# A change to a kernel

A Trainium2 kernel in raw Bass. Each change is traced through the code before it is run; then its result is given, and at the end why.

## The inputs

From the reference program:

~~~python
D_MODEL = 1024
BATCH = 1
SEQ = 512
DEPTH = 2
GRID_W = 64
CTX_LEN = 256
N_MIXERS = 2
HEAD_DIM = 64
N_Q_HEADS = D_MODEL // HEAD_DIM
N_KV_HEADS = N_Q_HEADS // 4
GQA_GROUP = N_Q_HEADS // N_KV_HEADS
Q_DIM = N_Q_HEADS * HEAD_DIM
KV_DIM = N_KV_HEADS * HEAD_DIM
WINDOW = 128
ATTN_BLOCK = 128
ROPE_THETA = 10000.0
ROPE_AXIS_DIM = HEAD_DIM // 2
CONV_WIDTH = 3
D_FF_DENSE = 2816
N_EXPERTS = 8
TOP_K = 2
D_FF_EXPERT = 3584
MOE_BLOCK = 128
LN_EPS = 1e-5
MASK_VALUE = -1e30
DEEPNORM_ALPHA = (2 * DEPTH) ** 0.25
DEEPNORM_BETA = (8 * DEPTH) ** -0.25
N_ATTN_LAYERS = (DEPTH + N_MIXERS - 1) // N_MIXERS
N_CONV_LAYERS = DEPTH // N_MIXERS
N_DENSE_LAYERS = (DEPTH + 1) // 2
N_MOE_LAYERS = DEPTH // 2
kernel_name = 'hybrid_window_gqa_shortconv_moe_dit'
_drawn_inputs = setup_inputs
def setup_inputs(seed: int = 0) -> dict:
    key = jax.random.key(seed)
    ks = jax.random.split(key, 22)
    D = D_MODEL
    def nrm(k, shape, scale):
        return jax.random.normal(k, shape, jnp.float32) * scale
    return {
        'x': nrm(ks[0], (BATCH, SEQ, D), 1.0),
        'c': nrm(ks[1], (BATCH, D), 1.0),
        'ctx': nrm(ks[2], (BATCH, CTX_LEN, D), 1.0),
        'c_ctx': nrm(ks[3], (D,), 1.0),
        'w_mod': nrm(ks[4], (DEPTH, D, 6 * D), 0.5 * D ** -0.5),
        'b_mod': nrm(ks[5], (DEPTH, 6 * D), 0.01),
        'ln_g': 1.0 + nrm(ks[6], (DEPTH, 2, D), 0.02),
        'ln_b': nrm(ks[7], (DEPTH, 2, D), 0.02),
        'attn_w_qkv': nrm(ks[8], (N_ATTN_LAYERS, D, Q_DIM + 2 * KV_DIM), D ** -0.5),
        'attn_w_o': nrm(ks[9], (N_ATTN_LAYERS, Q_DIM, D), Q_DIM ** -0.5 * DEEPNORM_BETA),
        'attn_sink': nrm(ks[10], (N_ATTN_LAYERS, N_Q_HEADS), 0.5),
        'conv_w_in': nrm(ks[11], (N_CONV_LAYERS, D, 3 * D), D ** -0.5),
        'conv_w': nrm(ks[12], (N_CONV_LAYERS, CONV_WIDTH, D), CONV_WIDTH ** -0.5),
        'conv_w_out': nrm(ks[13], (N_CONV_LAYERS, D, D), D ** -0.5 * DEEPNORM_BETA),
        'ffn_w1': nrm(ks[14], (N_DENSE_LAYERS, D, D_FF_DENSE), D ** -0.5),
        'ffn_w3': nrm(ks[15], (N_DENSE_LAYERS, D, D_FF_DENSE), D ** -0.5),
        'ffn_w2': nrm(ks[16], (N_DENSE_LAYERS, D_FF_DENSE, D), D_FF_DENSE ** -0.5 * DEEPNORM_BETA),
        'moe_router': nrm(ks[17], (N_MOE_LAYERS, D, N_EXPERTS), D ** -0.5),
        'moe_w1': nrm(ks[18], (N_MOE_LAYERS, N_EXPERTS, D, D_FF_EXPERT), D ** -0.5),
        'moe_w3': nrm(ks[19], (N_MOE_LAYERS, N_EXPERTS, D, D_FF_EXPERT), D ** -0.5),
        'moe_w2': nrm(ks[20], (N_MOE_LAYERS, N_EXPERTS, D_FF_EXPERT, D), D_FF_EXPERT ** -0.5 * DEEPNORM_BETA),
    }
def setup_inputs(seed=0):
    import zlib
    import numpy as np
    out = dict(_drawn_inputs(seed))
    spreads = {}
    factors = {'ctx': 6.689, 'c_ctx': 3.238, 'b_mod': 6.411, 'attn_sink': 64.0}
    for name, (base, spread) in spreads.items():
        noise = np.random.default_rng([zlib.crc32(name.encode()), seed]).standard_normal(out[name].shape)
        drawn = base * np.exp(spread * noise) if base else spread * noise
        out[name] = __import__('jax').numpy.asarray(drawn.astype(out[name].dtype))
    for name, factor in factors.items():
        out[name] = (out[name] * factor).astype(out[name].dtype)
    return out
~~~

## The kernel

This version passes the check below. Parts that the changes do not touch are left out, as marked.

~~~python
from contextlib import ExitStack, contextmanager
import concourse.bass as bass
from concourse import mybir
F32 = mybir.dt.float32
F32R = mybir.dt.float32r
I32 = mybir.dt.int32
U32 = mybir.dt.uint32
ALU = mybir.AluOpType
ACT = mybir.ActivationFunctionType
AX = mybir.AxisListType
P = 128
D = 1024
KD = D // P
T = 512
CTX = 256
HD = 64
NH = 16
NKV = 4
FF = 2816
NE = 8
FE = 3584
UNIT = 2048
BLK = 128
NBLK = T // BLK
WIN = 3 * BLK
NKEY = CTX + WIN
FF_PARTS = (8, 6, 8)
GROUPS = FE // 512
# ... lines 29 to 34 stand in the diff
MASKED = -1e30
DOWN6 = ([0, 1], [2, 3, 4], [5, 6, 7])
NPAIR = NBLK * NH // 2
# ... lines 38 to 44 left out
MOD_A = 8
MOD_E = 12
MOD_B = 4
# ... lines 48 to 57 left out
N_RC = 272
class Turns:
    def __init__(self):
        self.at, self.levels = {}, []
    def n(self, key):
        v = self.at.get(key, 0) + 1
        self.at[key] = v
        for i, per in self.levels:
            if per.get(key):
                v = i * per[key] + v
        return v
    def skip(self, key, k):
        self.at[key] = self.at.get(key, 0) + k
# ... lines 71 to 74 left out
    def loop(self, eng, count, per, start=0):
        before = dict(self.at)
        with eng.Fori(start, start + count) if isinstance(count, int) else eng.Fori(0, count) as i:
            self.levels.append((i - start if start else i, per))
            yield i
            self.levels.pop()
        for key in set(per) | set(self.at):
            did = self.at.get(key, 0) - before.get(key, 0)
            assert did == per.get(key, 0), (key, did, per.get(key, 0))
            if isinstance(count, int):
                self.at[key] = before.get(key, 0) + count * did
def program(nc, small, xT_in, ctxT_in, rope, maskin, rconst, lnrow, w_mod, w_pre, w_moe, out):
    with ExitStack() as ctx:
        def sem(name):
            return ctx.enter_context(nc.semaphore(name))
        base = 16512
        limit = 229344
        cur = [base]
        def put(name, shape, dt, at=None):
            size = 4
            for s in shape[1:]:
                size *= s
            off = cur[0] if at is None else at
            t = nc.alloc_sbuf_tensor_at(name, shape, dt, offset=off)
            if at is None:
                cur[0] += size
                assert cur[0] <= limit, (name, cur[0])
            else:
                assert at + size <= limit, (name, at + size)
            return t
        RAW = [put(f"raw{i}", [P, UNIT], F32) for i in range(4)]
# ... lines 106 to 109 left out
        o_xz = cur[0]
        XZ = put("xz", [P, KD, T], F32)
        o_ah = cur[0]
        AH = put("ah", [P, KD, T], F32R)
        o_al = cur[0]
        AL = put("al", [P, KD, T], F32R)
        SMALL = put("small", [P, N_SM], F32)
        MOD = put("mod", [P, 2, 2 * 48], F32)
# ... lines 118 to 123 stand in the diff
        LSUM = put("lsum", [P, NH], F32)
        ES = put("es", [P, NH], F32)
        RS = put("rs", [P, NH], F32)
        NSINK = put("nsink", [P, NH], F32)
        CWG = put("cwg", [P, 3, 2], F32)
        cur[0] = (cur[0] + 63) // 64 * 64
        r2 = cur[0]
        Q = put("q", [P, KD, T], F32, r2)
        CX = put("cx", [P, KD, CTX], F32, r2)
# ... lines 133 to 164 left out
        assert r2 + 47104 + 28672 <= limit and r2 + 45152 <= o
        HF = put("hf", [P, KD, T], F32, o_ah)
        HT = put("ht", [P, 4, D], F32, o_al)
        XTH = put("xth", [P, KD, CAP], F32R, o_xz)
        XTL = put("xtl", [P, KD, CAP], F32R, o_xz + 8192)
        XR = put("xr", [P, 4, D], F32, r2)
        RAW += [put(f"raw{i}", [P, UNIT], F32, r2 + 16384 + 8192 * (i - 4)) for i in (4, 5)]
        XG = put("xg", [P, 2, D], F32, r2 + 32768)
        HH = put("hh", [P, 2, CAP], F32R, r2 + 40960)
# ... lines 174 to 179 stand in the diff
        LOB = put("lob", [P, 2, KD, 256], F32R, o_al)
        HI5 = put("hi5", [P, UNIT], F32R, r2 + 49152)
        LO5 = put("lo5", [P, UNIT], F32R, r2 + 57344)
        RT = put("rt", [P, N_RC], F32, r2 + 45088)
        ZT = put("zt", [P, D], F32, r2 + 46176)
# ... lines 185 to 190 left out
        o = r2 + 65536
        LG = put("lg", [P, 4, NE], F32, o + 1088)
        MX = put("mx", [P, 4, 8], F32, o + 1216)
        IX = put("ix", [P, 4, 8], U32, o + 1344)
        IXF = put("ixf", [P, 4, 2], F32, o + 1472)
        OH = put("oh", [P, 2, 4, NE], F32, o + 1504)
        MM = put("mm", [P, 4, NE], F32, o + 1760)
        DD = put("dd", [P, 4, 4], F32, o + 1888)
# ... lines 199 to 213 stand in the diff
        YG = [[put(f"yg{i}{c}", [P, D], F32, base + 16384 + 8192 * i + 4096 * c) for c in range(2)] for i in range(2)]
        ZF = [put(f"zf{i}", [P, D], F32, base + 32768 + 4096 * i) for i in range(4)]
        BST = put("bst", [P, 2, 6], F32, base + 49152)
# ... lines 217 to 223 stand in the diff
        raw_used = [sem(f"raw_used{i}") for i in range(6)]
        hi_ready = [sem(f"hi_ready{i}") for i in range(6)]
        unit_done = [sem(f"unit_done{i}") for i in range(3)]
        pair_free = [sem(f"pair_free{i}") for i in range(3)]
        modw_in, pool_step, mod_sums = sem("w_mod_in"), sem("pool_step"), sem("mod_sums")
        mod_full, mrow_ready = sem("mod_full"), sem("mrow_ready")
        mod_free = sem("mod_free")
        silp_zero, sel_ready, alpha_done, cg_ready = map(sem, ("silp_zero", "sel_ready", "alpha_done", "cg_ready"))
        dve_step = sem("dve_step")
        silc_ready, idr_ready = sem("silc_ready"), sem("idr_ready")
        xz_ready, hf_ready = sem("xz_ready"), sem("hf_ready")
        tmp_ready, ah_ready, al_ready = map(sem, ("tmp_ready", "ah_ready", "al_ready"))
        ctx_tmp, cxh_ready, cxl_ready = map(sem, ("ctx_tmp", "cxh_ready", "cxl_ready"))
        kv_ready, rope_done = sem("kv_ready"), sem("rope_done")
        mid_done, s_full, nm_ready, pr_ready = sem("mid_scores_done"), sem("scores_full"), sem("max_ready"), sem("probs_ready")
        pt_full, pta_ready, ptd_ready, av_done = map(sem, ("pt_full", "pta_ready", "ptd_ready", "av_done"))
        sa_ready, es_ready, rs_ready, rb_full = map(sem, ("sink_arg_ready", "sink_exp_ready", "rsum_ready", "rsum_rows_full"))
        rrow_ready, nt_ready, oh_ready, ol_ready = map(sem, ("rsum_rows_ready", "attn_out_ready", "oh_ready", "ol_ready"))
        z_ready, sq_ready, stats_in, stats_full, m2_ready, var_ready, sd_ready = map(sem, (
            "z_ready", "sq_ready", "stats_in", "stats_full", "m2_ready", "var_ready", "sd_ready"))
        sg_ready, f_ready, fh_ready, fl_ready = map(sem, ("silu_ready", "f_ready", "fh_ready", "fl_ready"))
        cs_ready, yc_ready = sem("cs_ready"), sem("yc_ready")
        lg_full, mask_ready, pos_full, gate_in, gate_exp = map(sem, (
            "logits_full", "choice_ready", "pos_full", "gate_in", "gate_exp"))
        tr_full, tr_free = sem("rows_full"), sem("rows_free")
        dest_ready, routed = sem("dest_ready"), sem("routed")
        zero_ready, zeroed, scattered = sem("zero_ready"), sem("zeroed"), sem("scattered")
# ... lines 251 to 256 stand in the diff
        dg_ready, g2_full, g2_ready = sem("dg_ready"), sem("g2_full"), sem("g2_ready")
        yg_in = [sem(f"yg_in{i}") for i in range(2)]
        yg_free = sem("yg_free")
        z_part, n_ready, zg_ready, out_last = map(sem, ("z_part", "n_ready", "zg_ready", "out_last"))
        v_ready, sdf_ready, out_ready, out_done = map(sem, ("v_ready", "sdf_ready", "out_ready", "out_done"))
# ... lines 262 to 264 left out
        ident = sm("ident")
# ... lines 266 to 274 left out
        def raw8(s):
            return RAW[s][:].rearrange("p (k n) -> p k n", k=KD)
# ... lines 277 to 279 left out
        def ring_per(units):
            per = {}
            for r in SLOT[units]:
# ... lines 283 to 294 stand in the diff
        def times(per, n):
            return {k: v * n for k, v in per.items()}
        def window(b):
# ... lines 298 to 400 left out
        def attention_pe(pe):
# ... lines 402 to 404 left out
            def scores(s):
# ... lines 406 to 408 left out
                first, last = win[0] * BLK, (win[-1] + 1) * BLK
                def part(f, c, n, keys):
                    rows_ = slice(HD * f, HD * f + HD)
# ... lines 412 to 439 left out
            def row_sums(t):
                pe.wait_ge(rs_ready, t + 1)
                for q in range(2):
                    for f in range(2):
                        h = batch_cols(t).start + 2 * q + f
                        ins = pe.matmul(PSF[HD * f:HD * f + HD, ROWS_AT + q * BLK:ROWS_AT + (q + 1) * BLK],
                                        RS[:, h:h + 1].to_broadcast([P, HD]), ident, start=True, stop=True,
                                        skip_group_check=True, tile_position=(0, HD * f))
                return ins
            def turn(p, g):
# ... lines 450 to 455 left out
            def values(p, chunks):
                b, kp, n = p // 8, p % 8 // 4, n_keys(p)
                for c in chunks:
                    for f in range(2):
# ... lines 460 to 462 left out
                        ins = pe.matmul(PS[HD * f:HD * f + HD, 7, (p % 2) * BLK:(p % 2 + 1) * BLK], v,
                                        PTS[p % 2][:, n * f + c, :], start=(c == 0), stop=(c == n - 1),
                                        skip_group_check=True, tile_position=(0, HD * f))
# ... lines 466 to 500 left out
        def _(sp):
            t = Turns()
            sp.dma_start(SMALL[:], small).then_inc(small_in, 16)
            def load(slot, src):
                sp.wait_ge(raw_used[slot], t.n(("raw", slot)))
                sp.dma_start(RAW[slot][:], src).then_inc(raw_loaded[slot], 16)
# ... lines 507 to 516 left out
            sp.dma_start(SIN[:], rope[:, T:2 * T]).then_inc(rope_in, 16)
# ... lines 518 to 523 left out
            for name, count, units in SEGMENTS[2:]:
                per = {k: v for k, v in ring_per(units).items() if k[0] == "raw"}
                if count > 1:
                    with t.loop(sp, count, per) as i:
                        for j, r in enumerate(SLOT[units]):
                            load(r, w_pre[bass.ds(i * units + (u0 + j), 1), :, :].rearrange("o p n -> (o p) n"))
                else:
                    for j, r in enumerate(SLOT[units]):
                        load(r, w_pre[u0 + j])
                u0 += count * units
# ... lines 534 to 564 stand in the diff
            for i in range(4):
                sp.wait_ge(out_ready, i + 1) if i < 3 else sp.wait_ge(out_last, 1)
                sp.dma_start(outv[i], ZF[i][:]).then_inc(out_done, 16)
            sp.wait_ge(out_done, 64)
        @block.gpsimd
        def _(pool):
            pool.wait_ge(ol_ready, 4 * NBLK)
            pool.dma_start(RT[:], rconst).then_inc(rc_in, 16)
            pool.wait_ge(zero_ready, 1)
            with pool.Fori(0, N_ROWS // P) as a:
                pool.dma_start(xg_d[bass.ds(a * P, P), :], ZT[:]).then_inc(zeroed, 16)
            with pool.Fori(NE * CAP // P, N_ROWS // P) as a:
                pool.dma_start(yg_d[bass.ds(a * P, P), :], ZT[:]).then_inc(zeroed, 16)
            pool.wait_ge(zeroed, 16 * (N_ROWS + MAX_OVER * CAP) // P)
# ... lines 579 to 587 left out
            for u in range(n_units):
                n, slot = u // MOD_B, u % (2 * MOD_B)
# ... lines 590 to 594 left out
                pool.tensor_tensor(MT[:], w[:, 0:4], w[:, 4:8], ALU.add).then_inc(pool_step, 1)
# ... lines 596 to 598 left out
                pool.tensor_tensor(MT[:, 0:2], MT[:, 0:2], MT[:, 2:4], ALU.add).then_inc(pool_step, 1)
                pool.wait_ge(pool_step, u * 4 + 3)
                pool.tensor_tensor(MSB[:, slot:slot + 1, :], MT[:, 0:1, :], MT[:, 1:2, :], ALU.add).then_inc(pool_step, 1)
                pool.wait_ge(pool_step, u * 4 + 4)
                pool.sem_inc(mod_sums, 1)
            pool.sem_inc(raw_used[3], 1)
            pool.wait_ge(dest_ready, 1)
            pool.wait_ge(tr_free, 4)
            for c in range(2):
                for i in range(4):
                    pool.indirect_dma_start(xg_d[:, :], bass.IndirectOffsetOnAxis(ap=DI[:, c, i:i + 1], axis=0),
                                            HT[:, i, :], None).then_inc(scattered, 16)
            pool.wait_ge(scattered, 16 * 8)
# ... lines 612 to 623 stand in the diff
            with pool.Fori(0, NE - 1) as e:
# ... lines 625 to 644 stand in the diff
                pool.wait_ge(n_ready, i + 1)
                pool.tensor_tensor(ZF[i][:], ZF[i][:], LNR[:, 0, :], ALU.mult).then_inc(zg_ready, 1)
                pool.wait_ge(zg_ready, i + 1)
                pool.tensor_tensor(ZF[i][:], ZF[i][:], LNR[:, 1, :], ALU.add).then_inc(out_ready, 1)
        @block.scalar
        def _(act):
            t = Turns()
            def full_split(r, h):
                act.wait_ge(raw_loaded[r], t.n(("raw", r)) * 16)
                act.wait_ge(unit_done[h], t.n(("hs", h)))
                act.activation(HI[h][:], RAW[r][:], ACT.Copy).then_inc(hi_ready[h], 1)
            def done(h):
                act.wait_ge(unit_done[h], t.n(("ud", h)) + 1)
            for s in raw_used:
                act.sem_inc(s, 1)
            for s in unit_done:
                act.sem_inc(s, 1)
            for s in pair_free:
# ... lines 663 to 668 stand in the diff
            act.wait_ge(silp_zero, 1)
            act.activation(SILP[:, :, 0:2], sm("cc").rearrange("p (k v) -> p k v", v=2), ACT.Silu).then_inc(silc_ready, 1)
            act.activation(IDR[:], ident, ACT.Copy).then_inc(idr_ready, 1)
            def mod_row(p):
                act.wait_ge(raw_used[2 * (p % 2) + 1], 2 + p // 2)
                act.activation(MP[p][:], PS[:, p, :], ACT.Copy).then_inc(mrow_ready, 1)
# ... lines 675 to 680 left out
            def mod_part(e):
                act.wait_ge(raw_used[3], 4 + e)
                act.wait_ge(mod_full, 1)
                act.activation(MP[e][:], PS[:, 6, :], ACT.Copy).then_inc(mrow_ready, 1)
            cnt = {"tmp": 0}
# ... lines 686 to 720 left out
            for name, count, units in SEGMENTS:
# ... lines 722 to 784 left out
                if name == "co":
                    layer_norm(3)
                    for k in range(KD):
                        act.wait_ge(tmp_ready, cnt["tmp"] + k + 1)
                        act.activation(HF[:, k, :], XZ[:, k, :], ACT.Identity, bias=COEF[:, 3, 1, k:k + 1],
                                       scale=COEF[:, 3, 0, k:k + 1]).then_inc(hf_ready, 1)
                        act.wait_ge(hf_ready, k + 1)
                        scale_x(3, k)
            def high(j):
                r, h = WHERE[j]
                act.wait_ge(raw_loaded[r], t.n(("raw", r)) * 16)
                act.activation(HI_OF[j], raw8(r), ACT.Copy).then_inc(hi_ready[h], 1)
            act.wait_ge(unit_done[0], t.n(("hs", 0)))
            high(0)
            act.wait_ge(unit_done[1], t.n(("hs", 1)))
            high(1)
            act.wait_ge(gate_in, 1)
            act.activation(DD[:, 1, :], DD[:, 0, :], ACT.Exp).then_inc(gate_exp, 1)
            for i in range(8):
                act.wait_ge(tr_full, i + 1)
                dst = HT[:, i, :] if i < 4 else XR[:, i - 4, :]
                act.activation(dst.rearrange("p (b n) -> p b n", b=2), PS[:, 2 + 2 * (i % 2):4 + 2 * (i % 2), :],
                               ACT.Copy).then_inc(tr_free, 1)
            act.wait_ge(tr_free, 8)
            act.sem_inc(pair_free[1], 1)
            act.sem_inc(pair_free[2], 1)
            act.wait_ge(routed, 1)
            act.wait_ge(unit_done[2], t.n(("hs", 2)))
            act.preload_act_table(ACT.Silu)
            def silu(q):
                act.wait_ge(up_done[q], t.n(("up", q)))
# ... lines 816 to 821 stand in the diff
                act.wait_ge(xt_full, t.n("xt"))
                act.activation(XTH[:, 2 * q:2 * q + 2, :].rearrange("p k n -> p (k n)"), PS[:, q, :],
                               ACT.Copy).then_inc(xth_ready, 1)
            def result(r):
                act.wait_ge(y_full, r)
                act.wait_ge(ys_free, r)
                act.activation(YS[:, 0, :].rearrange("p (b n) -> p b n", b=2), PS[:, 4:6, :], ACT.Copy).then_inc(ys_a, 1)
# ... lines 829 to 852 left out
            turn = dict(RAW_TURN)
# ... lines 854 to 860 left out
            with t.loop(act, NE - 1, turn_e) as e:
                with t.loop(act, GROUPS - 1, turn):
                    group()
                group(e + 1)
# ... lines 865 to 870 stand in the diff
                    for j in range(5):
                        high(j)
                    for i in range(4):
                        token_tiles(i)
                    with t.loop(act, GROUPS - 1, turn):
# ... lines 876 to 878 left out
            act.activation(G2R[:].rearrange("p (b n) -> p b n", b=2), PS[:, 0:2, :], ACT.Copy).then_inc(g2_ready, 1)
            for i in range(4):
                act.wait_ge(yg_in[i % 2], 32 * (i // 2 + 1))
                act.activation(ZF[i][:], YG[i % 2][0][:], ACT.Copy, scale=GA[:, 0, i:i + 1]).then_inc(z_part, 1)
# ... lines 883 to 885 left out
        def _(dve):
            t = Turns()
            def step(ins):
                ins.then_inc(dve_step, 1)
                dve.wait_ge(dve_step, t.n("step"))
# ... lines 891 to 896 left out
            def mod_batch(n):
                first = MOD_A + MOD_E + n * MOD_B
# ... lines 899 to 1011 left out
            for name, count, units in SEGMENTS:
# ... lines 1013 to 1026 left out
                elif name == "q":
                    per = dict(ringp)
                    per.update({"step": 6, "rope": 4, ("rel", id(pair_free[0])): 1, ("rel", id(pair_free[1])): 1})
                    with t.loop(dve, count, per) as i:
                        for j, h in enumerate(svs):
# ... lines 1032 to 1035 left out
                            for c in range(2):
                                dst = Q[:, bass.ds(i * 4 + (2 * j + c), 1), :].rearrange("p o n -> p (o n)")
# ... lines 1038 to 1099 left out
                else:
# ... lines 1101 to 1109 left out
                    tiles = DOWN6 if name == "dn1" else [[2 * j, 2 * j + 1] for j in range(4)]
# ... lines 1111 to 1113 left out
                    for j, h in enumerate(svs):
# ... lines 1115 to 1118 left out
                        for k in tiles[j]:
                            bank = k % 4
                            ins = residual(k, PS[:, bank, :], gate)
                            if lastpart:
# ... lines 1123 to 1125 left out
                                if k % 2:
                                    dve.sem_inc(pair_free[bank // 2], 1)
                                sums(k)
                            else:
                                step(ins)
                                if k % 2:
                                    dve.sem_inc(pair_free[bank // 2], 1)
                    if lastpart:
                        stage = {"o": 1, "dn2": 2, "co": 3}[name]
                        norm_start(stage)
                        dve.sem_inc(mod_free, 1)
# ... lines 1137 to 1140 left out
                        else:
                            for k in range(KD):
                                dve.tensor_tensor(XZ[:, k, :], XZ[:, k, :], RSTD[:], ALU.mult).then_inc(tmp_ready, 1)
            def low_part(j):
                r, h = WHERE[j]
                dve.wait_ge(hi_ready[h], t.n(("hs", h)))
                dve.tensor_tensor(LO_OF[j], raw8(r), HI_OF[j].bitcast(F32), ALU.subtract).then_inc(raw_used[r], 1)
            low_part(0)
            low_part(1)
            dve.wait_ge(lg_full, 1)
            dve.tensor_copy(LG[:, 0:2, :], PS[:, 0:2, 0:NE])
            step(dve.tensor_copy(LG[:, 2:4, :], PS[:, 6:8, 0:NE]))
            dve.sem_inc(pair_free[0], 1)
# ... lines 1154 to 1162 left out
            dve.tensor_tensor(MM[:], OH[:, 0], OH[:, 1], ALU.add).then_inc(mask_ready, 1)
            dve.tensor_tensor(DD[:, 0, :], MX[:, :, 1], MX[:, :, 0], ALU.subtract).then_inc(gate_in, 1)
            dve.wait_ge(gate_exp, 1)
            step(dve.tensor_scalar(DD[:, 2, :], DD[:, 1, :], 1.0, None, ALU.add))
            step(dve.reciprocal(GA[:, 0, :], DD[:, 2, :]))
            step(dve.tensor_tensor(GA[:, 1, :], DD[:, 1, :], GA[:, 0, :], ALU.mult))
            dve.wait_ge(pos_full, 1)
            step(dve.tensor_copy(RF[:, 0:8], PS[:, 0, 32:40]))
# ... lines 1171 to 1176 stand in the diff
                dve.tensor_tensor(PB[:, i, :], PS[:, 0, 8 * i:8 * i + 8], RT[:, 264:272], ALU.add)
                ins = dve.tensor_tensor(PT1[:, i, :], PT1[:, i, :], ADJ[:], ALU.mult)
            step(ins)
            dve.sem_inc(pair_free[0], 1)
            step(dve.tensor_tensor(PB[:], PB[:], PT1[:], ALU.add))
            for c in range(2):
                step(dve.tensor_tensor(PT1[:], OH[:, c], PB[:], ALU.mult))
                step(dve.tensor_reduce(DF[:, c, :], PT1[:], AX.X, ALU.add))
            dve.tensor_copy(DI[:], DF[:]).then_inc(dest_ready, 1)
            step(dve.tensor_copy(RF[:, 11:12], OV[:, 1, 7:8]))
# ... lines 1187 to 1193 stand in the diff
                dve.wait_ge(se_ready, t.n("se"))
                dve.tensor_tensor(HE[:], SE[:], up_view(q, 1), ALU.mult).then_inc(he_ready, 1)
            def hidden(q):
                dve.wait_ge(hh_ready, t.n("hh"))
                dve.tensor_tensor(HL[:].rearrange("p a n -> p (a n)"), PS[:, 2 * q, :],
                                  HH[:].rearrange("p a n -> p (a n)").bitcast(F32), ALU.subtract).then_inc(hl_ready, 1)
# ... lines 1200 to 1205 stand in the diff
            def result(r):
                dve.wait_ge(y_full, r)
                dve.wait_ge(ys_free, r)
                dve.tensor_copy(YS[:, 1, :].rearrange("p (b n) -> p b n", b=2), PS[:, 6:8, :]).then_inc(ys_b, 1)
# ... lines 1210 to 1234 left out
            turn = {("hs", h): 1 for _, h in WHERE.values()}
# ... lines 1236 to 1251 left out
            n_over = dve.value_load(RI[0:1, 11:12], min_val=0, max_val=MAX_OVER)
# ... lines 1253 to 1298 left out
        def _(pe):
# ... lines 1300 to 1326 left out
            def mod_unit(r, outs):
                pe.wait_ge(raw_loaded[r], t.n(("raw", r)) * 16)
                for k in range(KD):
                    j = 32 * (k % 4)
                    ins = pe.matmul(outs[j:j + 32, :], SILP[:, k, :], raw8(r)[:, k, :], start=(k < 4), stop=(k >= 4),
                                    skip_group_check=True, tile_position=(0, j))
# ... lines 1333 to 1354 left out
            def mod_cols(e):
# ... lines 1356 to 1358 left out
                for c in range(4):
                    at = 4 * e + c
                    ins = pe.matmul(PS[:, 7, at:at + 1], MP[e][:, c * P:(c + 1) * P], SEL[:, 0:1], start=True, stop=True,
                                    skip_group_check=True)
# ... lines 1363 to 1378 left out
            for name, count, units in SEGMENTS:
# ... lines 1380 to 1384 left out
                if name == "kv":
                    for r, h, j in pos:
# ... lines 1387 to 1400 left out
                        else:
                            pair(2)
                            for m in range(6):
                                bank, col = 3 + m // 2, (m % 2) * 256
# ... lines 1405 to 1480 left out
            def rows(i):
# ... lines 1482 to 1485 left out
                src = HF if i < 4 else XZ
# ... lines 1487 to 1499 left out
            for j in range(4):
                ins = pe.matmul(PS[:, 0, 32:40], ones, MM[:, j, :], start=(j == 0), stop=(j == 3),
                                skip_group_check=True)
# ... lines 1503 to 1507 left out
            def arrived(j):
                r, _ = WHERE[j]
                pe.wait_ge(raw_used[r], t.n(("raw", r)) + 1)
            def token_tiles(i):
                q = XT_ORDER[i]
                for k in (2 * q, 2 * q + 1):
                    for s in range(2):
# ... lines 1515 to 1524 stand in the diff
                    for i, k in enumerate(ks):
                        if r is not None and s == 0 and i % 2 == 0:
                            pe.wait_ge(xtl_ready, r * 4 - (3 - i // 2))
# ... lines 1528 to 1545 stand in the diff
                        for b in range(2):
                            ins = three(PS[:, 4 + 2 * s + b, :], HH[:, k, cols_], HL[:, k, cols_],
                                        hi[:, k, b * 512:(b + 1) * 512], lo[:, k, b * 512:(b + 1) * 512],
                                        first and k == 0, True)
# ... lines 1550 to 1598 stand in the diff
                                skip_group_check=True)
            ins.then_inc(g2_full, 1)
def kernel(**inputs):
# ... lines 1602 to 1619 left out
    up = np.stack([w1, w3], axis=2).reshape(FF // P, P, UNIT)
# ... lines 1621 to 1631 left out
    for name, count, units in SEGMENTS:
# ... lines 1633 to 1644 left out
    def put(name, v):
        lo, hi = SM[name]
        small[:, lo:hi] = v.reshape(P, hi - lo)
# ... lines 1648 to 1687 left out
~~~

## The check

Each version is built for the chip and then run in the instruction-level simulator with its race detector on. The run must end, and the outputs must be finite and agree with the reference within bounds. A version can fail by a data race, a semaphore race, a deadlock, NaN or inf, wrong values, a read of memory that it has not written, or a refusal by the build. The simulator fills memory that was never written with NaN and refuses most reads of bytes that still belong to an earlier tile.

## Change 1, to the kernel above

~~~diff
--- before.py
+++ after.py
@@ -29,6 +29,9 @@
 CAP = 256
 MAX_OVER = 2 * T // (CAP + 1)
 N_ROWS = (NE + MAX_OVER) * CAP
+PIECE = 32
+PIECES = 2
+N_YROWS = N_ROWS + NE * PIECES * PIECE
 ALPHA = 4 ** 0.25
 EPS = 1e-5
 SCALE = HD ** -0.5
@@ -118,6 +121,7 @@
         COEF = put("coef", [P, 4, 4, KD], F32)
         CG = put("cg", [P, KD], F32)
         SILC = put("silc", [P, KD, 2], F32)
+        o_idr = cur[0]
         IDR = put("idr", [P, P], F32R)
         NRM = put("nrm", [P, NH], F32)
         NM = put("nm", [P, NH], F32)
@@ -174,6 +178,8 @@
         HL = put("hl", [P, 2, CAP], F32R, r2 + 43008)
         SE = put("se", [P, 2, CAP], F32, r2 + 45056)
         HE = put("he", [P, 2, CAP], F32, r2 + 47104)
+        RAWP = [put("rawp0", [P, 2, KD, 256], F32, base), put("rawp1", [P, 2, KD, 256], F32, r2 + 16384)]
+        HTF = put("htf", [P, 2, PIECES * PIECE], F32, o_idr)
         HIA = put("hia", [P, 2, KD, 256], F32R, o_hi)
         LOA = put("loa", [P, 2, KD, 256], F32R, o_lo)
         HIB = put("hib", [P, 2, KD, 256], F32R, o_ah)
@@ -199,15 +205,19 @@
         PB = put("pb", [P, 4, NE], F32, o + 1952)
         PT1 = put("pt1", [P, 4, NE], F32, o + 2080)
         DF = put("df", [P, 2, 4], F32, o + 2208)
-        RF = put("rf", [P, 16], F32, o + 2240)
-        OV = put("ov", [P, 3, NE], F32, o + 2304)
-        ADJ = put("adj", [P, NE], F32, o + 2400)
+        OV = put("ov", [P, 3, NE], F32, o + 2240)
+        ADJ = put("adj", [P, NE], F32, o + 2336)
+        RF = put("rf", [P, 28], F32, o + 2368)
+        BEYOND = put("beyond", [P, 4, NE], F32, o)
+        SHIFT = put("shift", [P, 2, NE], F32, o + 128)
+        XTF = put("xtf", [P, KD, PIECES * PIECE], F32, o)
         YS = put("ys", [P, 2, D], F32, r2 + 68608)
-        o = r2 + 68000 // 32 * 32
+        o = r2 + 68096
         DI = put("di", [P, 2, 4], U32, o)
         GA = put("ga", [P, 2, 4], F32, o + 32)
-        RI = put("ri", [P, 16], I32, o + 64)
-        assert o + 128 <= limit
+        RI = put("ri", [P, 28], I32, o + 64)
+        DIY = put("diy", [P, 2, 4], U32, o + 192)
+        assert o + 224 <= r2 + 68608
         LNR = put("lnr", [P, 2, D], F32, base)
         G2R = put("g2r", [P, D], F32, base + 8192)
         DG = put("dg", [P, KD, P], F32, base + 12288)
@@ -217,7 +227,7 @@
         BAG = put("bag", [P, 4], F32, base + 49280)
         PS = ctx.enter_context(nc.psum_tensor("ps", [P, 8, 512], F32))
         xg_d = nc.dram_tensor("dispatched_x", [N_ROWS, D], F32).ap()
-        yg_d = nc.dram_tensor("expert_y", [N_ROWS, D], F32).ap()
+        yg_d = nc.dram_tensor("expert_y", [N_YROWS, D], F32).ap()
         small_in, xin, cxin, rope_in, mask_in, rc_in, lnr_in = map(sem, (
             "small_in", "x_in", "ctx_in", "rope_in", "mask_in", "routing_const_in", "lnrow_in"))
         raw_loaded = [sem(f"raw_loaded{i}") for i in range(6)]
@@ -251,6 +261,9 @@
         ht_full = sem("ht_full")
         xg_in, xt_full, xth_ready, xtl_ready = map(sem, ("xg_in", "xt_full", "xth_ready", "xtl_ready"))
         se_ready, he_ready, hh_ready, hl_ready = map(sem, ("se_ready", "he_ready", "hh_ready", "hl_ready"))
+        load_turn = sem("load_turn")
+        up_raw_free = [sem("up_first_raw_free"), sem("up_second_raw_free")]
+        down_raw_free = [sem("down_first_raw_free"), sem("down_second_raw_free")]
         up_done = [sem("up_first_done"), sem("up_second_done")]
         y_full, ys_a, ys_b, ys_free, y_out = map(sem, ("y_full", "ys_a", "ys_b", "ys_free", "y_out"))
         y_done, pool_turn = sem("expert_y_done"), sem("pool_turn")
@@ -283,12 +296,14 @@
                 for key in ("raw", "hs", "ud"):
                     per[(key, r)] = per.get((key, r), 0) + 1
             return per
-        WHERE = {0: (0, 0), 1: (1, 1), 5: (2, 5), 2: (3, 3), 3: (4, 4), 4: (5, 2)}
+        WHERE = {0: (0, 0), 1: (1, 1), 5: (2, 5), 4: (3, 2), 2: (4, 3), 3: (5, 4)}
+        FREED = {0: up_raw_free[0], 2: up_raw_free[1], 4: down_raw_free[0], 5: down_raw_free[1]}
         HI_OF = {0: HIA[:, 0], 1: HIA[:, 1], 2: HIB[:, 0], 3: HIB[:, 1], 4: HI[2][:].rearrange("p (k n) -> p k n", k=KD),
                  5: HI5[:].rearrange("p (k n) -> p k n", k=KD)}
         LO_OF = {0: LOA[:, 0], 1: LOA[:, 1], 2: LOB[:, 0], 3: LOB[:, 1], 4: LO[2][:].rearrange("p (k n) -> p k n", k=KD),
                  5: LO5[:].rearrange("p (k n) -> p k n", k=KD)}
         RAW_TURN = {("raw", r): 1 for r in range(6)}
+        LOAD_TURN = {**RAW_TURN, **{("freed", j): 1 for j in FREED}}
         XT_ORDER = (0, 1, 3, 2)
         def up_view(q, half):
             return PS[:, 2 * q:2 * q + 2, 256 * half:256 * half + 256]
@@ -534,31 +549,36 @@
             t.skip(("raw", 3), 1)
             def unit(i):
                 return w_moe[bass.ds(i, 1), :, :].rearrange("o p n -> (o p) n") if not isinstance(i, int) else w_moe[i]
+            def expert_unit(j, src):
+                if j in FREED:
+                    sp.wait_ge(FREED[j], t.n(("freed", j)))
+                    sp.sem_inc(load_turn, 1)
+                load(WHERE[j][0], src)
             def first_units(at, units):
                 for j in units:
-                    load(WHERE[j][0], unit(at + j))
+                    expert_unit(j, unit(at + j))
             def next_units(at):
                 for j in (0, 1):
-                    load(WHERE[j][0], unit(at + (6 + j)))
-                load(WHERE[5][0], unit(at + 5))
+                    expert_unit(j, unit(at + (6 + j)))
+                expert_unit(5, unit(at + 5))
                 for j in (2, 3, 4):
-                    load(WHERE[j][0], unit(at + (6 + j)))
-            first_units(0, (0, 1, 2))
+                    expert_unit(j, unit(at + (6 + j)))
+            first_units(0, (0, 1, 4))
             sp.wait_ge(stats_in, 3)
-            first_units(0, (3, 4))
+            first_units(0, (2, 3))
             sp.wait_ge(routed, 1)
             sp.wait_ge(xg_in, 16)
-            with t.loop(sp, NE * GROUPS - 1, RAW_TURN) as g:
+            with t.loop(sp, NE * GROUPS - 1, LOAD_TURN) as g:
                 next_units(g * 6)
-            load(WHERE[5][0], unit((NE * GROUPS - 1) * 6 + 5))
+            expert_unit(5, unit((NE * GROUPS - 1) * 6 + 5))
             n_over = sp.value_load(RI[0:1, 11:12], min_val=0, max_val=MAX_OVER)
             with sp.If(n_over > 0):
-                with t.loop(sp, n_over, times(RAW_TURN, GROUPS)) as x:
+                with t.loop(sp, n_over, times(LOAD_TURN, GROUPS)) as x:
                     e = sp.value_load(RI[0:1, bass.ds(x + 8, 1)], min_val=0, max_val=NE - 1)
                     first_units(e * (6 * GROUPS), (0, 1, 2, 3, 4))
-                    with t.loop(sp, GROUPS - 1, RAW_TURN) as g:
+                    with t.loop(sp, GROUPS - 1, LOAD_TURN) as g:
                         next_units(e * (6 * GROUPS) + g * 6)
-                    load(WHERE[5][0], unit(e * (6 * GROUPS) + (6 * GROUPS - 1)))
+                    expert_unit(5, unit(e * (6 * GROUPS) + (6 * GROUPS - 1)))
             sp.wait_ge(y_done, 1)
             sp.dma_start(LNR[:], lnrow.rearrange("p (a n) -> p a n", a=2)).then_inc(lnr_in, 16)
             outv = out[0].rearrange("(t p) d -> t p d", p=P)
@@ -612,12 +632,19 @@
             def rows(buf, i):
                 at = slice(i * CAP, (i + 1) * CAP) if isinstance(i, int) else bass.ds(i * CAP, CAP)
                 return buf[at, :].rearrange("(s p) n -> p s n", p=P)
-            def store(i, n):
+            def store(i, n, landed, pieces):
                 pool.wait_ge(ys_a, n + 1)
                 pool.wait_ge(ys_b, n + 1)
                 pool.sem_inc(pool_turn, 1)
                 pool.dma_start(rows(yg_d, i), YS[:]).then_inc(y_out, 16)
-                pool.wait_ge(y_out, n * 16)
+                if pieces:
+                    at = i * (PIECES * PIECE) + N_ROWS
+                    for c in range(4):
+                        dst = yg_d[bass.ds(at, PIECES * PIECE), c * 256:(c + 1) * 256]
+                        pool.dma_start(dst.rearrange("(a p) n -> p a n", a=PIECES),
+                                       YS[c * PIECE:(c + 1) * PIECE, 1, 0:512].rearrange("p (a n) -> p a n", a=PIECES)
+                                       ).then_inc(y_out, 16)
+                pool.wait_ge(y_out, landed)
                 pool.sem_inc(ys_free, 1)
             pool.wait_ge(routed, 1)
             pool.dma_start(XG[:], rows(xg_d, 0)).then_inc(xg_in, 16)
@@ -625,20 +652,22 @@
                 pool.wait_ge(xt_full, e * 4 + 4)
                 pool.sem_inc(pool_turn, 1)
                 pool.dma_start(XG[:], rows(xg_d, e + 1)).then_inc(xg_in, 16)
-                store(e, e + 1)
-            store(NE - 1, NE)
+                store(e, e + 1, e * 80 + 80, True)
+            pool.sem_inc(xg_in, 16)
+            store(NE - 1, NE, NE * 80, True)
             n_over = pool.value_load(RI[0:1, 11:12], min_val=0, max_val=MAX_OVER)
             with pool.If(n_over > 0):
+                pool.wait_ge(xt_full, NE * 4 + 4)
                 with pool.Fori(0, n_over) as x:
                     pool.dma_start(XG[:], rows(xg_d, x + NE)).then_inc(xg_in, 16)
-                    store(x + NE, x + (NE + 1))
+                    store(x + NE, x + (NE + 1), x * 16 + (NE * 80 + 16), False)
             pool.sem_inc(y_done, 1)
             for i in range(4):
                 if i >= 2:
                     pool.wait_ge(yg_free, i - 1)
                 for c in range(2):
                     pool.indirect_dma_start(YG[i % 2][c][:, :], None, yg_d[:, :],
-                                            bass.IndirectOffsetOnAxis(ap=DI[:, c, i:i + 1], axis=0)
+                                            bass.IndirectOffsetOnAxis(ap=DIY[:, c, i:i + 1], axis=0)
                                             ).then_inc(yg_in[i % 2], 16)
             pool.wait_ge(lnr_in, 16)
             for i in range(3):
@@ -663,6 +692,8 @@
                 act.sem_inc(s, 1)
             act.sem_inc(mod_free, 1)
             act.sem_inc(ys_free, 1)
+            for s in up_raw_free + down_raw_free:
+                act.sem_inc(s, 1)
             act.sem_inc(ys_a, 1)
             act.wait_ge(small_in, 16)
             act.activation(SILC[:].rearrange("p k v -> p (k v)"), sm("cc"), ACT.Silu)
@@ -816,6 +847,8 @@
                 act.activation(SE[:], up_view(q, 0), ACT.Silu).then_inc(se_ready, 1)
             def hidden(q):
                 act.wait_ge(ht_full, t.n("ht"))
+                act.activation(HTF[:], PS[:, 2 * q, :].rearrange("p (k n) -> p k n", k=2)[:, :, P:P + PIECES * PIECE],
+                               ACT.Copy)
                 act.activation(HH[:].rearrange("p a n -> p (a n)"), PS[:, 2 * q, :], ACT.Copy).then_inc(hh_ready, 1)
             def token_tiles(i):
                 q = XT_ORDER[i]
@@ -865,6 +898,7 @@
             with t.loop(act, GROUPS - 1, turn):
                 group()
             last_group(NE)
+            t.skip("xt", 4)
             n_over = act.value_load(RI[0:1, 11:12], min_val=0, max_val=MAX_OVER)
             with act.If(n_over > 0):
                 with t.loop(act, n_over, turn_e) as x:
@@ -1171,6 +1205,7 @@
             step(dve.tensor_scalar(OV[:, 0, :], RF[:, 0:8], float(CAP), None, ALU.is_gt))
             step(dve.tensor_tensor_scan(OV[:, 1, :], RT[:, 0:8], OV[:, 0, :], 0.0, ALU.mult, ALU.add))
             step(dve.tensor_scalar(ADJ[:], OV[:, 1, :], float(CAP), float((NE - 2) * CAP), ALU.mult, ALU.add))
+            dve.tensor_scalar(BEYOND[:].rearrange("p t e -> p (t e)"), PS[:, 0, 0:32], float(P), None, ALU.is_ge)
             dve.tensor_scalar(PT1[:].rearrange("p t e -> p (t e)"), PS[:, 0, 0:32], float(CAP), None, ALU.is_ge)
             step(dve.tensor_tensor(ADJ[:], ADJ[:], RT[:, 264:272], ALU.subtract))
             for i in range(4):
@@ -1187,7 +1222,24 @@
             for x in range(MAX_OVER):
                 step(dve.tensor_scalar(OV[:, 2, :], OV[:, 1, :], float(x), None, ALU.is_le))
                 step(dve.tensor_reduce(RF[:, 8 + x:9 + x], OV[:, 2, :], AX.X, ALU.add))
-            step(dve.tensor_copy(RI[:, 0:12], RF[:, 0:12]))
+            cnt = RF[:, 0:8]
+            for i, low_end in enumerate((P, P + PIECE)):
+                step(dve.tensor_scalar(SHIFT[:, 0, :], cnt, float(low_end), None, ALU.is_gt))
+                step(dve.tensor_scalar(SHIFT[:, 1, :], cnt, float(low_end + PIECE), None, ALU.is_le))
+                step(dve.tensor_tensor(RF[:, 12 + 8 * i:20 + 8 * i], SHIFT[:, 0, :], SHIFT[:, 1, :], ALU.mult))
+            step(dve.tensor_copy(RI[:], RF[:]))
+            step(dve.tensor_tensor(SHIFT[:, 0, :], RF[:, 12:20], RF[:, 20:28], ALU.add))
+            step(dve.tensor_scalar(SHIFT[:, 1, :], RT[:, 264:272], PIECES * PIECE / CAP - 1.0, float(N_ROWS - P),
+                                   ALU.mult, ALU.add))
+            step(dve.tensor_tensor(SHIFT[:, 0, :], SHIFT[:, 0, :], SHIFT[:, 1, :], ALU.mult))
+            for i in range(4):
+                ins = dve.tensor_tensor(BEYOND[:, i, :], BEYOND[:, i, :], SHIFT[:, 0, :], ALU.mult)
+            step(ins)
+            step(dve.tensor_tensor(PB[:], PB[:], BEYOND[:], ALU.add))
+            for c in range(2):
+                step(dve.tensor_tensor(PT1[:], OH[:, c], PB[:], ALU.mult))
+                step(dve.tensor_reduce(DF[:, c, :], PT1[:], AX.X, ALU.add))
+            step(dve.tensor_copy(DIY[:], DF[:]))
             dve.wait_ge(tr_free, 8)
             dve.sem_inc(routed, 1)
             def gated(q):
@@ -1200,6 +1252,8 @@
             def token_tiles(i):
                 q = XT_ORDER[i]
                 dve.wait_ge(xth_ready, t.n("xth"))
+                dve.tensor_copy(XTF[:, 2 * q:2 * q + 2, :],
+                                PS[:, q, :].rearrange("p (k n) -> p k n", k=2)[:, :, P:P + PIECES * PIECE])
                 dve.tensor_tensor(XTL[:, 2 * q:2 * q + 2, :].rearrange("p k n -> p (k n)"), PS[:, q, :],
                                   XTH[:, 2 * q:2 * q + 2, :].rearrange("p k n -> p (k n)").bitcast(F32),
                                   ALU.subtract).then_inc(xtl_ready, 1)
@@ -1515,10 +1569,22 @@
                         ins = pe.transpose(PS[:, q, (k % 2) * CAP + s * P:(k % 2) * CAP + (s + 1) * P],
                                            XG[:, s, k * P:(k + 1) * P], ident)
                 ins.then_inc(xt_full, 1)
-            def up(q, tiles, r=None):
+            def up(q, tiles, pieces, r=None):
                 for j in (2 * q, 2 * q + 1):
                     arrived(j)
                 hi, lo = ((HIA, LOA), (HIB, LOB))[q]
+                if pieces and r is not None:
+                    pe.wait_ge(xtl_ready, r * 4)
+                for a in range(pieces):
+                    outs = PS[:, 2 * q + 1, :].rearrange("p (h n) -> p h n", h=2)[:, :, 64 * a:64 * a + 64]
+                    for k in range(KD):
+                        for c in range(4):
+                            at = slice(c * PIECE, (c + 1) * PIECE)
+                            ins = pe.matmul(outs[at], XTF[:, k, a * PIECE:(a + 1) * PIECE],
+                                            RAWP[q][:, :, k, 64 * c:64 * c + 64], start=(k == 0), stop=(k == KD - 1),
+                                            skip_group_check=True, tile_position=(0, c * PIECE))
+                if pieces:
+                    ins.then_inc(up_raw_free[q], 1)
                 ks = [k for i in XT_ORDER for k in (2 * i, 2 * i + 1)] if r is not None else list(range(KD))
                 for s in range(tiles):
                     cols_ = slice(s * P, (s + 1) * P)
@@ -1528,18 +1594,35 @@
                         ins = three(PS[:, 2 * q + s, :], XTH[:, k, cols_], XTL[:, k, cols_],
                                     hi[:, :, k, :], lo[:, :, k, :], i == 0, i == KD - 1)
                 ins.then_inc(up_done[q], 1)
-            def turn_hidden(q, tiles):
+            def turn_hidden(q, tiles, pieces):
                 pe.wait_ge(he_ready, t.n("he"))
+                for a in range(pieces):
+                    for c in range(4):
+                        to = slice(64 * (c % 2), 64 * (c % 2) + 64)
+                        col = (c // 2) * CAP + P + a * PIECE
+                        pe.matmul(PS[to, 2 * q, col:col + PIECE], HE[:, 1, 64 * a:64 * a + 64],
+                                  ident[:, c * PIECE:(c + 1) * PIECE], start=True, stop=True, skip_group_check=True,
+                                  tile_position=(0, 64 * (c % 2)))
                 for k in range(2):
                     for s in range(tiles):
                         ins = pe.transpose(PS[:, 2 * q, k * CAP + s * P:k * CAP + (s + 1) * P],
                                            HE[:, s, k * P:(k + 1) * P], ident)
                 ins.then_inc(ht_full, 1)
-            def down(q, tiles, first=False):
+            def down(q, tiles, pieces, first=False):
                 arrived(4 + q)
                 pe.wait_ge(hl_ready, t.n("hl"))
                 hi = (HI[2], HI5)[q][:].rearrange("p (k n) -> p k n", k=2)
                 lo = (LO[2], LO5)[q][:].rearrange("p (k n) -> p k n", k=2)
+                raw = RAW[WHERE[4 + q][0]][:].rearrange("p (k n) -> p k n", k=2)
+                for a in range(pieces):
+                    for k in range(2):
+                        for c in range(4):
+                            at = slice(c * PIECE, (c + 1) * PIECE)
+                            ins = pe.matmul(PS[at, 6, 256 * a:256 * a + 256], HTF[:, k, a * PIECE:(a + 1) * PIECE],
+                                            raw[:, k, 256 * c:256 * c + 256], start=(first and a == 0 and k == 0),
+                                            stop=True, skip_group_check=True, tile_position=(0, c * PIECE))
+                if pieces:
+                    ins.then_inc(down_raw_free[q], 1)
                 for k in range(2):
                     for s in range(tiles):
                         cols_ = slice(s * P, (s + 1) * P)
@@ -1550,49 +1633,58 @@
                 return ins
             turn = {("raw", r): 1 for r in range(6)}
             turn.update({"he": 2, "hl": 2})
-            def expert(tiles, r, more):
-                up(0, tiles, r)
-                turn_hidden(0, tiles)
-                up(1, tiles)
+            def expert(tiles, pieces, r, following=True):
+                rows_ = (tiles, pieces)
+                if not pieces:
+                    for s in up_raw_free + down_raw_free:
+                        pe.sem_inc(s, GROUPS)
+                up(0, *rows_, r)
+                turn_hidden(0, *rows_)
+                up(1, *rows_)
                 pe.wait_ge(ys_a, r)
                 pe.wait_ge(ys_b, r)
-                down(0, tiles, True)
-                turn_hidden(1, tiles)
+                down(0, *rows_, True)
+                turn_hidden(1, *rows_)
                 with t.loop(pe, GROUPS - 1, turn):
-                    up(0, tiles)
-                    down(1, tiles)
-                    turn_hidden(0, tiles)
-                    up(1, tiles)
-                    down(0, tiles)
-                    turn_hidden(1, tiles)
-                if more:
+                    up(0, *rows_)
+                    down(1, *rows_)
+                    turn_hidden(0, *rows_)
+                    up(1, *rows_)
+                    down(0, *rows_)
+                    turn_hidden(1, *rows_)
+                if following:
                     pe.wait_ge(xg_in, r * 16 + 16)
                     for i in range(3):
                         token_tiles(i)
-                down(1, tiles).then_inc(y_full, 1)
-                if more:
+                down(1, *rows_).then_inc(y_full, 1)
+                if following:
                     token_tiles(3)
-            def either(e, r, more):
-                count = pe.value_load(RI[0:1, bass.ds(e, 1)], min_val=0, max_val=T)
-                saved = dict(t.at)
-                with pe.If(count < P + 1):
-                    expert(1, r, more)
-                t.at = saved
-                with pe.If(count > P):
-                    expert(2, r, more)
             pe.wait_ge(xg_in, 16)
             for i in range(4):
                 token_tiles(i)
-            with t.loop(pe, NE - 1, times(turn, GROUPS)) as e:
-                either(e, e + 1, True)
-            either(NE - 1, NE, False)
+            with t.loop(pe, NE, times(turn, GROUPS)) as e:
+                count = pe.value_load(RI[0:1, bass.ds(e, 1)], min_val=0, max_val=T)
+                one_piece = pe.value_load(RI[0:1, bass.ds(e + 12, 1)], min_val=0, max_val=1)
+                two_pieces = pe.value_load(RI[0:1, bass.ds(e + 20, 1)], min_val=0, max_val=1)
+                saved = dict(t.at)
+                with pe.If(count < P + 1):
+                    expert(1, 0, e + 1)
+                t.at = dict(saved)
+                with pe.If(one_piece > 0):
+                    expert(1, 1, e + 1)
+                t.at = dict(saved)
+                with pe.If(two_pieces > 0):
+                    expert(1, 2, e + 1)
+                t.at = dict(saved)
+                with pe.If(count > P + PIECES * PIECE):
+                    expert(2, 0, e + 1)
             n_over = pe.value_load(RI[0:1, 11:12], min_val=0, max_val=MAX_OVER)
             with pe.If(n_over > 0):
                 with t.loop(pe, n_over, times(turn, GROUPS)) as x:
-                    pe.wait_ge(xg_in, x * 16 + 16 * (NE + 1))
+                    pe.wait_ge(xg_in, x * 16 + 16 * (NE + 2))
                     for i in range(4):
                         token_tiles(i)
-                    expert(2, x + (NE + 1), False)
+                    expert(2, 0, x + (NE + 1), False)
             pe.wait_ge(dg_ready, 1)
             for k in range(KD):
                 ins = pe.matmul(PS[:, k // 4, (k % 4) * P:(k % 4 + 1) * P], mean_w, DG[:, k, :], start=True, stop=True,
~~~

### Trace

1. Hunks in order.
   - Constants: `PIECE`, `PIECES`, `N_YROWS`.
   - `o_idr`: names IDR's address.
   - `RAWP`, `HTF`: views over RAW0/1, RAW4/5 and IDR.
   - Routing scratch: OV, ADJ, RF moved; RF and RI widened to 28; new BEYOND, SHIFT, XTF, DIY.
   - `yg_d` lengthened.
   - Five semaphores: `load_turn` and four raw-free.
   - `WHERE`: units 2, 3, 4 to slots 4, 5, 3; `FREED`, `LOAD_TURN`.
   - SP: loads wait on `FREED`.
   - Pool: store adds four piece DMAs; extra `xg_in` increment; gather by DIY.
   - ACT: initial increments, HTF copy, `t.skip("xt", 4)`.
   - DVE: BEYOND, flags, DIY, XTF.
   - PE: piece matmuls in up, turn_hidden and down; four branches per expert; spare token tiles after the last.

2. Does the scratch collide? From `o = r2 + 65536`: DF ends at 2240, OV 2336, ADJ 2368, and RF takes 112 bytes to 2480. DI starts at r2+68096, offset 2560. RI is 64..176 there and DIY 192..224, ending at r2+68320, below YS at 68608. XTF is 8·64·4 = 2048 bytes over LG..PB. OH and PB die in DVE order before XTF; MM was read by PE before `pos_full`. LO5 ends exactly at r2+65536. Disjoint.

3. Are RF's 28 columns written before `tensor_copy(RI[:], RF[:])`? Counts 0:8; MAX_OVER = 1024//257 = 3 gives 8..10; column 11 has its own copy; 12:28 come from the two-pass loop. All written, each by a `step`.

4. Is DIY right? For position p ≥ 128 in expert e flagged for pieces, the shift is 256e·(−0.75) + N_ROWS − 128, so 256e + p becomes N_ROWS + 64e + p − 128, provided RT 264:272 holds e·CAP as its use with ADJ suggests. Store writes at `i * 64 + N_ROWS`, row 32a+p, columns 256c. These agree.

5. Up pieces: stationary is 32 tokens of XTF, moving `RAWP[q][:, :, k, 64c:64c+64]`, out partitions 32c, bank 2q+1, columns h·256+64a. `start=(k == 0)` clears bits of bank × quadrant c only. For a=1 the clear meets the finished a=0 sums; the PSUM page of the Trainium skill says bits are cleared, not data, so those sums stay. SE and HE then hold hidden 64c+n at partition 32c+t, slot 1, column 64a+n.

6. turn_hidden pieces: `HE[:, 1, 64a:64a+64]` against `ident[:, 32c:...]` lands at partition 64(c%2)+n, column (c//2)·256+128+32a, which is hidden 64c+n. All four quadrants of those HE columns were written, so no stale value is multiplied by zero. Down pieces write bank 6 columns 256a; start only for first, a=0, k=0, clears each quadrant, and later writes onto clear bits overwrite. With tiles=1 the main path uses only banks 4 and 5. `YS[:, 1, 0:512]` is bank 6. Consistent.

7. Are HTF and XTF reused too early? ACT writes HTF after `ht_full`, which follows the previous down in PE order, and matmuls complete in order. PE reads it after `hl_ready`, which follows `hh_ready`, the activation after the HTF copy. For XTF, `wait_ge(xtl_ready, r * 4)` covers the first read; the next write follows `xt_full`, issued after the last up. Other IDR readers are in left-out lines.

8. Pool counts: five DMAs give 80 per expert; landed is 80, 160, ..., 640, then 656 + 16x for overflow. `xg_in`: 16 + 7·16 = 128, then sem_inc makes 144; the last expert waits 8·16+16 = 144. Can that increment replace a pending DMA? Store(6) needs result 7, which follows PE's wait for 128, so the DMAs have landed. Overflow waits 16·10 + 16x, matching. Spare tiles bring `xt_full` to 36; Pool waits 36, ACT skips four, and `xtl_ready` stays at 32 so that r=9 wants 36.

9. Do the loads cycle? SP order 0', 1', 5, 2', 3', 4' waits on up(0,g), down(1,g−1), up(1,g), down(0,g). PE runs up(0,g), down(1,g−1), up(1,g), down(0,g). No cycle in the printed order.

10. Do the raw-free counts name the right event? ACT gives 1. An expert with pieces adds one per up or down, seven in all, on matmul completion. One without pieces does `pe.sem_inc(s, GROUPS)` at its very start. Take expert 0 with pieces: `down_raw_free[1]` goes 1, 2, ..., 7, and its seventh increment to 8 hangs on the last piece matmul of the closing `down(1, *rows_)`. SP needs 8 before loading unit 5 of expert 1's group 0 into RAW2, the memory that matmul reads.

11. If expert 1 has no pieces, what stands on PE between that matmul and `pe.sem_inc(s, 7)`? The twelve remaining down matmuls, `token_tiles(3)` with four transposes and no wait, three `value_load`s, and the branch. No wait. The PSUM page of the Trainium skill says a sequencer instruction waits only for prior instructions to be dispatched, and the PE queue is 64 deep. So sem_inc can take 7 to 14 with the piece matmul pending, and SP's wait for 8 is met by the wrong increment.

12. Does another wait cover it? `load` also waits `raw_used[slot]`, but that counts DVE's low_part, finished before the piece matmuls started (`arrived(4 + q)`). `load_turn` is never waited on. The passing code's visible sem_incs after compute follow waits, as with `pool.wait_ge(pool_step, u * 4 + 4)` ahead of `pool.sem_inc(mod_sums, 1)`. The other three counters are safe: up's last increment precedes `he_ready`, and down(0)'s precedes the `hl_ready` of down(1).

13. Does it occur? It needs an expert of 129..192 tokens followed by one of ≤128 or >192. With 1024 choices over 8 experts, mean 128, such a neighbour pair is likely. Whether control flow drains PE is not shown.

14. Weighing. The arithmetic, spaces and counts close. The open place is `down_raw_free[1]`: its completion increment and the next expert's bulk sem_inc are unordered, so SP's wait can be met by either, and the RAW2 load may then overtake the piece read. The wait is met before the overwritten bytes, so a semaphore race is forecast, with a data race as its sequel. If a PE sem_inc is taken to follow earlier matmuls, the version would pass.

Verdict before the run: it fails with a semaphore race (chance of passing: 46 in 100).

### Result

The version read memory that it had not written, or went out of bounds.

~~~text
RuntimeError: Attempt to read data for sbuf tensor rawp0_128 (id: 85) accessed memory that's potentially conflicting with
  - raw0_49 (line 101, 
~~~

## Trying a fix

The message, cut after "(line 101,", refuses a read through `rawp0_128` because the bytes still belong to `raw0_49`. `load` writes each unit through `RAW[slot]`, but the piece matmuls of `up` read slots 0 and 1 as `RAWP[0]`, a second tensor at `base` that nothing writes. `RAWP[1]` makes the same slip over slots 4 and 5. The change's `RAWP` line and that operand set it off. A repair has to read each half through its writer. Two matmuls over `raw8` do so without altering loads or splits; finishing half 0 before half 1 keeps `start=(k == 0)` from clearing bits of an open sum. Steps 10 to 12 also leave `down_raw_free[1]` unordered; its bulk increment moves behind the `ys_a` and `ys_b` waits, which follow the previous expert's last matmul.

~~~diff
--- before.py
+++ after.py
@@ -179,5 +179,4 @@
         SE = put("se", [P, 2, CAP], F32, r2 + 45056)
         HE = put("he", [P, 2, CAP], F32, r2 + 47104)
-        RAWP = [put("rawp0", [P, 2, KD, 256], F32, base), put("rawp1", [P, 2, KD, 256], F32, r2 + 16384)]
         HTF = put("htf", [P, 2, PIECES * PIECE], F32, o_idr)
         HIA = put("hia", [P, 2, KD, 256], F32R, o_hi)
@@ -1578,10 +1577,12 @@
                 for a in range(pieces):
                     outs = PS[:, 2 * q + 1, :].rearrange("p (h n) -> p h n", h=2)[:, :, 64 * a:64 * a + 64]
-                    for k in range(KD):
-                        for c in range(4):
-                            at = slice(c * PIECE, (c + 1) * PIECE)
-                            ins = pe.matmul(outs[at], XTF[:, k, a * PIECE:(a + 1) * PIECE],
-                                            RAWP[q][:, :, k, 64 * c:64 * c + 64], start=(k == 0), stop=(k == KD - 1),
-                                            skip_group_check=True, tile_position=(0, c * PIECE))
+                    for h in range(2):
+                        raw = raw8(WHERE[2 * q + h][0])
+                        for k in range(KD):
+                            for c in range(4):
+                                at = slice(c * PIECE, (c + 1) * PIECE)
+                                ins = pe.matmul(outs[at, h, :], XTF[:, k, a * PIECE:(a + 1) * PIECE],
+                                                raw[:, k, 64 * c:64 * c + 64], start=(k == 0), stop=(k == KD - 1),
+                                                skip_group_check=True, tile_position=(0, c * PIECE))
                 if pieces:
                     ins.then_inc(up_raw_free[q], 1)
@@ -1637,5 +1638,5 @@
                 rows_ = (tiles, pieces)
                 if not pieces:
-                    for s in up_raw_free + down_raw_free:
+                    for s in up_raw_free + down_raw_free[:1]:
                         pe.sem_inc(s, GROUPS)
                 up(0, *rows_, r)
@@ -1644,4 +1645,6 @@
                 pe.wait_ge(ys_a, r)
                 pe.wait_ge(ys_b, r)
+                if not pieces:
+                    pe.sem_inc(down_raw_free[1], GROUPS)
                 down(0, *rows_, True)
                 turn_hidden(1, *rows_)
~~~

Every piece read now uses the tensor that the load wrote, in the same layout, and the last matmul of half 1 still signals `up_raw_free[q]` once. The later bulk increment keeps seven per expert; the load of unit 5 of group 0 needs only the earlier ones, so no cycle is expected. What remains is a hidden fault in the first run of the pieces: left-out readers of the reused bytes, or the detector's view of the shared counters. Passing is somewhat more likely than not. Chance of passing: 66 in 100.

The patched version stopped with an error in the simulator.

~~~text
RuntimeError: Attempt to update semaphore #196 xg_in but it's being used by a software dma
~~~

### A second try, on top of the first

The first fault is gone: the refused read of `rawp0_128` no longer appears, and another fault that it had hidden now shows. The message says that semaphore #196 `xg_in` is updated while a software DMA uses it. `xg_in` is the completion semaphore of the `XG` loads that Pool issues; `pool.sem_inc(xg_in, 16)`, added before the last store, raises it by hand. It stands for the ninth block, so that expert 7 meets `wait_ge(xg_in, r * 16 + 16)`, 144, before its spare token tiles. A repair has to supply those 16 by a DMA. Reloading block `NE - 1` once `xt_full` reaches `NE * 4` does: block 7's transposes have then read `XG`, and the overflow counts stay as they are. No other printed `sem_inc` names a DMA completion semaphore.

~~~diff
--- before.py
+++ after.py
@@ -653,5 +653,6 @@
                 pool.dma_start(XG[:], rows(xg_d, e + 1)).then_inc(xg_in, 16)
                 store(e, e + 1, e * 80 + 80, True)
-            pool.sem_inc(xg_in, 16)
+            pool.wait_ge(xt_full, NE * 4)
+            pool.dma_start(XG[:], rows(xg_d, NE - 1)).then_inc(xg_in, 16)
             store(NE - 1, NE, NE * 80, True)
             n_over = pool.value_load(RI[0:1, 11:12], min_val=0, max_val=MAX_OVER)
~~~

The eight real loads reach 128 and the reload reaches 144; the spare transposes then bring `xt_full` to 36, which the overflow path awaits before it writes `XG`. Block 7's tiles give 32 without help from Pool beyond store 6, so no cycle arises. `xg_in` is now raised only by DMAs. The PE branches and the piece paths through PSUM may not have run to the end yet, so a further hidden fault remains possible. Chance of passing: 70 in 100.

The patched version passed the check.

Both refusals are gone and the run ends with agreeing outputs; the patched version was not run on a chip. The two mends mostly quiet the check: the same bytes enter the same sums, and 144 is reached as before. The price is 64 instead of 32 matmuls per piece in `up` and a reload of block 7. The later `down_raw_free[1]` increment orders what steps 10 to 12 left open, but no run tested it alone. The second try's sentence that a repair has to supply those 16 by a DMA is too strict: keeping the last expert outside the loop without spare token tiles, as `either(NE - 1, NE, False)` did, would need no ninth increment there, though the overflow counts would then have to follow.

## Why change 1 failed

The deciding rule is the stated check's: most reads of bytes through a tensor other than the one that last wrote them are refused, whatever the address. It comes from the check and the message. In the passing kernel `load` and `raw8` both used `RAW`.

The second rule is the simulator's too: a semaphore that software DMAs complete on may not also be raised by hand. Before the change only DMAs raised `xg_in`. The DMA page of the Trainium skill likewise advises dedicating a semaphore to DMA.

On a chip the loaded unit would be read correctly: half j, chunk k, column n lies at the same byte under either name, and `arrived` waits for `low_part`, which follows the load. So for this failure only the checker objects.

The trace in hindsight. Step 5 settled partitions, columns and PSUM bits of the moving operand but did not ask which tensor had written it. Step 1 had called `RAWP` a view, although `put` allocates another tensor, and step 2 compared only the routing scratch.

Step 8 counted `xg_in` correctly and its order holds, since the DMAs of the first 128 have landed before the hand increment. It asked only whether the increment could replace a pending DMA, not whether a DMA's semaphore may be raised that way.

Steps 10 to 12 hold: 1 + 7 = 8 is awaited, and the bulk increment follows the last piece matmul with no wait between. No run tested that concern. The patched version places that increment after the `ys_a` and `ys_b` waits, which follow the previous expert's last matmul. Step 14 ranked this possible race first, while any run that takes a piece branch meets the refusal. Its last sentence is false: with that race set aside, the version would still have been refused, first over `rawp0` and then over `xg_in`.

To carry over. When a change lays a new tensor over a buffer and reads it under the new name, find the write made under that same name before the first read. When it raises a semaphore by hand, look for DMAs that complete on it. In this simulator equal addresses, right counts and correct waits are not enough.
